# A change to a kernel

A Trainium2 kernel in raw Bass. Each change is traced through the code before it is run; then its result is given, and at the end why.

## The inputs

From the reference program:

~~~python
D_MODEL = 1024
BATCH = 1
SEQ = 512
DEPTH = 2
MEM_LEN = 256
D_MIX = D_MODEL
GLA_WIDTH = 3 * D_MIX // 8
GLA_HEADS = 4
GLA_DV = GLA_WIDTH // GLA_HEADS
GLA_DK = GLA_DV // 2
GLA_RANK = 16
GLA_TAU = 16.0
GLA_CHUNK = 64
DSA_WIDTH = 3 * D_MIX // 8
DSA_DH = 64
DSA_HEADS = DSA_WIDTH // DSA_DH
IDX_HEADS = 8
IDX_DIM = 64
TOPK_MAX = 256
Q_BLOCK = 128
CONV_CH = D_MIX - GLA_WIDTH - DSA_WIDTH
CONV_WIDTH = 31
NUM_BUCKETS = 32
MAX_DISTANCE = 128
X_HEADS = 4
X_DH = 64
N_GROUPS = 4
EXPERTS_PER_GROUP = 4
N_EXPERTS = N_GROUPS * EXPERTS_PER_GROUP
TOPK_EXPERTS = 2
D_EXPERT = 512
NORM_EPS = 1e-6
IN_SIZES = (GLA_HEADS * GLA_DK, GLA_HEADS * GLA_DK, GLA_WIDTH, GLA_RANK, GLA_WIDTH,
            DSA_WIDTH, DSA_WIDTH, DSA_WIDTH, IDX_HEADS * IDX_DIM, IDX_DIM, IDX_HEADS,
            2 * CONV_CH)
D_IN = sum(IN_SIZES)
kernel_name = "hybrid_gla_dsa_conformer_hmoe"
~~~

The reference program's inputs, by name, type and shape:

~~~text
x: float32 [1, 512, 1024]
mem: float32 [1, 256, 1024]
rel_bias: float32 [32, 6]
norm_mix: float32 [2, 1024]
w_in: float32 [2, 1024, 3416]
gla_wa2: float32 [2, 16, 192]
gla_ba: float32 [2, 192]
gla_onorm: float32 [2, 96]
dsa_qnorm: float32 [2, 64]
dsa_knorm: float32 [2, 64]
conv_w: float32 [2, 31, 256]
conv_b: float32 [2, 256]
conv_ln_g: float32 [2, 256]
conv_ln_b: float32 [2, 256]
w_out: float32 [2, 1024, 1024]
norm_x: float32 [2, 1024]
norm_mem: float32 [2, 1024]
w_cq: float32 [2, 1024, 256]
w_ckv: float32 [2, 1024, 512]
x_qnorm: float32 [2, 64]
x_knorm: float32 [2, 64]
w_co: float32 [2, 256, 1024]
norm_ffn: float32 [2, 1024]
w_rg: float32 [2, 1024, 4]
b_rg: float32 [2, 4]
w_re: float32 [2, 1024, 16]
b_re: float32 [2, 16]
w_gate: float32 [2, 16, 1024, 512]
w_up: float32 [2, 16, 1024, 512]
w_down: float32 [2, 16, 512, 1024]
~~~

## The kernel

This version passes the check below. Parts that the changes do not touch are left out, as marked.

~~~python
from contextlib import ExitStack
import concourse.bass as bass
from concourse import mybir
import numpy as np
F32 = mybir.dt.float32
I32 = mybir.dt.int32
U32 = mybir.dt.uint32
U8 = mybir.dt.uint8
F32R = mybir.dt.float32r
ALU = mybir.AluOpType
ACT = mybir.ActivationFunctionType
AX = mybir.AxisListType.X
P = 128
D, S, L, M = 1024, 512, 2, 256
KD = D // P
NT = S // P
GH, GK, GV, RANK = 4, 48, 96, 16
# ... lines 18 to 20 left out
CC, CW = 256, 31
# ... lines 22 to 32 left out
HALVES = [1, 2, 4, 8, 16, 32, 64]
NLEV = len(HALVES)
SIZES = dict(gq=GH * GK, gk=GH * GK, gv=GH * GV, lr=RANK, gr=GH * GV, dq=AH * AD, dk=AH * AD, dv=AH * AD,
             iq=IH * ID, ik=ID, iw=IH, ca=CC, cg=CC)
# ... lines 37 to 40 left out
CHUNKS = [
# ... lines 42 to 46 left out
    [(0, COL["ca"], 2 * CC)],
    [(64 * h, COL["gq"] + GK * h, 64) for h in range(GH)] + [(256 + 64 * h, COL["gk"] + GK * h, 64) for h in range(GH)],
    [(0, COL["gv"], GH * GV)],
    [(0, COL["gr"], GH * GV)],
]
LOADED = [sum(w for _, _, w in c) for c in CHUNKS]
def host_constants():
# ... lines 54 to 56 left out
    before = (p < c).astype(np.float32)
# ... lines 58 to 64 left out
    steps = np.ones((P, S), np.float32)
    steps[:, ::P] = 0.0
    tok = (p + P * np.arange(NT)[None, :]).astype(np.float32)
    gated = ((p // 64 == c[:, 0:2]) & (p % 64 < GK)).astype(np.float32)
    cf = np.concatenate([ident, same_head, before, iota, tok, steps, gated], 1)
# ... lines 70 to 75 left out
GC = GH * GV // P
# ... lines 77 to 98 left out
def program(nc, A, out):
    ctx = ExitStack()
    with ctx:
# ... lines 102 to 107 left out
        def view(t, off, *shape, rows=P):
            n = int(np.prod(shape))
            ap = t[0:rows, off:off + n]
            names = "abcd"[:len(shape)]
            if len(shape) > 1:
                ap = ap.rearrange(f"p ({' '.join(names)}) -> p {' '.join(names)}",
                                  **{names[i]: shape[i] for i in range(1, len(shape))})
            return ap
# ... lines 116 to 119 left out
        cmask = sb("cmask", [P, (NLEV + 1) * P], U8)
# ... lines 121 to 137 left out
        before, iota = cf[:, 2 * P:3 * P], cf[:, 3 * P:4 * P]
        tok = cf[:, 4 * P:4 * P + NT]
        steps = cf[:, 4 * P + NT:4 * P + NT + S]
        gated = cf[:, 4 * P + NT + S:4 * P + NT + S + 2]
        vecs = cf[:, 4 * P + NT + S + 2:]
        masks = cmask[:, :].rearrange("p (l t) -> p l t", t=P)
        psw = ctx.enter_context(nc.psum_tensor("ps", [P, 8 * 512], F32))
        ps = [psw[:, 512 * i:512 * i + 512] for i in range(8)]
# ... lines 146 to 162 left out
        sN = {n: sem(n) for n in (
            "proj_done", "proj_out", "dots_done", "heads_in", "rests_in",
            "relu_done", "relu_used", "causal_done", "conv_done", "sq_ready", "sum_done", "sums_root", "normed",
            "a_done", "sig_abs", "sig_ln", "b_ready", "lev_d", "lev_e", "lev_q", "lev_k", "lev_mm", "lev_cp", "at_zero",
# ... lines 167 to 185 left out
        def numbers(group):
            first, last = min(x.num for x in group), max(x.num for x in group)
            assert last - first + 1 == len(group), "a group of semaphores has others in between"
            return range(first, last + 1)
# ... lines 190 to 193 left out
            def do(ins, mark=None, wait=True):
                s = sN[mark] if mark else own
                count[s] = count.get(s, 0) + 1
                ins.then_inc(s, 1)
                if wait:
                    eng.wait_ge(s, count[s])
            return do
        def root(do, out, src, n, mark, wait=True):
            do(nc.scalar.activation(out, src, ACT.Sqrt, bias=epst[0:out.shape[0], :], scale=1.0 / n), mark, wait=wait)
        def inverse_roots(act, do, banks, n, summed, mark, rows=P, outs=None):
# ... lines 204 to 221 left out
        mixg = lay("mixg", [P, GH, S])
# ... lines 223 to 225 left out
        sq = lay("sq", [P, 2, S])
        rs = lay("rs", [P, 2, S])
# ... lines 228 to 258 left out
        rsw = rs[:, :, :].rearrange("p n s -> p (n s)")
# ... lines 260 to 296 left out
        def row_inverse(dve, do, t, mark=None):
            dve.wait_ge(sN["rows_root"], t + 1)
            do(nc.vector.reciprocal(small[:, 12 + t:13 + t], small[:, 4 + t:5 + t]), mark, wait=mark is None)
        def row_out(dve, do, l, t, q, mark):
            dve.wait_ge(sN["rows_tr"], 2 * t + q + 1)
            at = NPC * l + PC["gmix"] + 4 * q
            do(nc.vector.tensor_tensor(hT[:, 4 * q:4 * q + 4, P * t:P * t + P], ps[4 + q][:, :].rearrange("p (c t) -> p c t", t=P),
                                       vecs[:, at:at + 4].unsqueeze(2).to_broadcast([P, 4, P]), ALU.mult), mark, wait=False)
        def idle_products(n):
            for _ in range(n):
                nc.tensor.matmul(ps[7], ones[:, :], ones[:, 0:1].to_broadcast([P, 512]), start=True, stop=True)
# ... lines 308 to 315 left out
        block = ctx.enter_context(nc.Block())
        for l in range(L):
            def pc(name, i=0, rows=P):
                at = NPC * l + PC[name] + i
                return vecs[0:rows, at:at + 1]
            def gains(name, c, n):
                at = NPC * l + PC[name] + c
                return vecs[:, at:at + n].unsqueeze(2).to_broadcast([P, n, P])
            convw, wa2 = taps[:, l, :, :], wa2s[:, l, :, :]
            wide = [rs[:, 0, :], rs[:, 1, :], sq[:, 0, :], sq[:, 1, :]]
            ik2 = sq[:, 1, :]
            gq, gk, b = (view(arena, up + 1024 * i, 2, S) for i in range(3))
            gv = view(arena, up + 3072, NT, GH * GV)
            gr = view(arena, up + 4608, GC, S)
            AT = view(arena, up + 6656, NT, GH, P)
# ... lines 331 to 337 stand in the diff
            csig = view(arena, up + 8704 + 2 * (S + CW - 1), 2, S)
            one_head = view(arena, up + 8704 + 2 * (S + CW - 1) + 2 * S, len(HEAD_PAIRS), P)
            relu = view(scratch, 0, 4, S)
            ld, lq = (view(scratch, 1024 * i, 2, S) for i in range(2))
            lg, bm, pT = (view(scratch, 1024 * i, 2, S) for i in range(3))
            dq, dk = view(scratch, 3072, 3, S), view(scratch, 4608, 3, S)
            dv = view(scratch, 6144, NT, AH * AD)
            iq = mixg[:, :, :]
            wo = [view(arena, at * D, D) for at in WO_AT]
            wckv = view(scratch, 3072, KD, 512)
            wcq = view(arena, up + 4096, KD, 256)
            wco = view(arena, up + 6144, 2, D)
            memT = view(arena, up + 8192, KD, M)
            ckT = view(arena, up + 10240, 2, M)
            cv = view(arena, up + 10752, 2, XH * XD)
            cqT = view(arena, up + 11264, 2, S)
            mem = view(arena, 2 * SLOT + D, 2, D)
            mixgw = mixg[:, :, :].rearrange("p h s -> p (h s)")
# ... lines 356 to 373 left out
            JOBS = [(0, 0, ID + RANK + IH, "T", "ik", 0)]
# ... lines 375 to 378 left out
            JOBS += [(5, P * i, P, "T", "ca", i) for i in range(2)] + [(5, CC + P * i, P, "T", "cg", i) for i in range(2)]
            JOBS += [(6, P * i, P, "T", "gq", i) for i in range(2)] + [(6, 2 * P + P * i, P, "T", "gk", i) for i in range(2)]
            JOBS += [(7, 0, GH * GV, "tok", "gv", i) for i in range(NT)]
            JOBS += [(None, 0, P, "kt", "kt", i) for i in range(2)]
            JOBS += [(8, 0, P, "T", "gr", 0)] + [(None, 0, P, "upd", "upd", c) for c in range(3)]
            JOBS += [(8, P, P, "T", "gr", 1)] + [(None, 0, GV, "o", "o", h) for h in range(2)]
            JOBS += [(8, 2 * P, P, "T", "gr", 2)] + [(None, 0, GV, "o", "o", h) for h in range(2, GH)]
            NJ = len(JOBS)
            def k_of(chunk):
                return chunk % NSLOT
            def chunks_loaded(chunk):
                return 16 * sum(len(CHUNKS[c]) for c in range(k_of(chunk), chunk + 1, NSLOT))
            def done(name):
                return max(n for n, j in enumerate(JOBS) if j[4] == name) + 1
            DEST = dict(iq=lambda i: iq[:, i, :],
                        ca=lambda i: cin[:, i, CW - 1:], cg=lambda i: csig[:, i, :], dq=lambda i: dq[:, i, :],
                        dk=lambda i: dk[:, i, :], dv=lambda i: dv[:, i, :], gq=lambda i: gq[:, i, :],
                        gk=lambda i: gk[:, i, :], gv=lambda i: gv[:, i, :], gr=lambda i: gr[:, i, :],
                        kt=lambda i: kdecT[:, :, i, :])
            AFTER_IDX = done("iq")
            STEPS = [(i, h) for i in range(NT) for h in range(AH)]
            NS = len(STEPS)
            DOTS = [(i, h) for i in range(NT) for h in range(IH)]
# ... lines 402 to 408 stand in the diff
            def filler(names, steps):
                return sum(LENGTH[JOBS[n][4]] for n, c in parts if JOBS[n][4] in names) + sum(attention(n) for n in steps)
            parts, pace = [], 0.0
# ... lines 412 to 422 stand in the diff
                    mine.append(left.pop(0))
                    spent += LENGTH[JOBS[mine[-1][0]][4]]
                work_of.append(mine)
            def ended_in(n):
                return [j for j, c in work_of[n] if c == (KD if JOBS[j][0] is not None else 1) - 1]
            def step_of(job):
                return next(n for n in range(NS) if job in ended_in(n))
            PRODUCTS = [None] + [(v, e) for v in range(NLEV) for e in range(2)]
# ... lines 431 to 442 stand in the diff
                return range(a, b)
            def vector_us(n):
                i, h = STEPS[n]
                us = 0.55 + 0.13 * (i + 1)
                us += 2.5 if n == LEV0 + 3 else 0.0
                us += 1.5 if 0 <= n - LEV0 - 4 < BY_BLOCKS else 0.0
                us += 0.8 if 0 <= n - LEV0 - 2 < NLEV else 0.0
                us += 1.3 if 0 <= n - LEV0 < NLEV else 0.0
                us += 1.6 * len(rounds_of(n))
                us += 1.3 if n == FACTORED else 2.7 if n == FACTORED + 1 else 0.0
                us += 1.9 if n == STATES else 0.0
                return us
            def taps_spread():
                tap_us, taken, spread = 0.8, 0, {}
                pace = (sum(vector_us(n) for n in range(FIRST_TAP, LAST_TAP + 1)) + 2 * CW * tap_us) / (LAST_TAP + 1 - FIRST_TAP)
                owed = 0.0
                for n in range(FIRST_TAP, LAST_TAP + 1):
                    owed += pace - vector_us(n)
                    k = 2 * CW - taken if n == LAST_TAP else max(0, min(2 * CW - taken, int(owed / tap_us + 0.5)))
# ... lines 462 to 466 left out
            def taps_of(n):
                return TAPS.get(n, range(0))
# ... lines 469 to 471 left out
            def halves(a, half):
                return a.rearrange("p i t -> p (i t)").rearrange("p (n w) -> p n w", w=2 * half)
            @block.sync
            def _(sp):
# ... lines 476 to 485 left out
                for n in range(NSLOT, len(CHUNKS)):
                    sp.wait_ge(sN["proj_done"], max(m for m, j in enumerate(JOBS) if j[0] == n - NSLOT) + 1)
                    load_chunk(sp, l, n)
                    if n == NSLOT and l == 0:
# ... lines 490 to 495 left out
                        sp.dma_start(bfar[:, :], A["rel_bias"][NB - 1:NB, :].to_broadcast([P, AH]))\
# ... lines 497 to 503 left out
                sp.wait_ge(sN["proj_done"], done("cg"))
# ... lines 505 to 508 left out
                sp.wait_ge(sN["proj_done"], done("gv"))
                sp.dma_start(view(arena, SLOT, 4, D), w[:, GC:GC + 4, :]).then_inc(sN["wor_in"], 16)
                sp.wait_ge(sN["proj_done"], done("o"))
# ... lines 512 to 515 left out
                sp.wait_ge(sN["pv_done"], NS)
# ... lines 517 to 520 left out
            def _(pe):
# ... lines 522 to 554 left out
                def project(n, chunks=range(KD)):
                    chunk, col, width, kind, name, i = JOBS[n]
                    k = chunk % NSLOT
                    first = JOBS.index(next(j for j in JOBS if j[0] == chunk))
                    if n == first and 0 in chunks:
# ... lines 560 to 582 left out
                def update(n):
                    c = JOBS[n][5]
                    pe.wait_ge(sN["proj_out"], max(n - 1, done("kt"), done("gv")))
                    for i in range(2):
                        last = nc.tensor.matmul(ps[n % 2][:, 192 * i:192 * i + 192], kdecT[:, c, i, :],
                                                gv[:, c, 192 * i:192 * i + 192], start=True, stop=True)
                    last.then_inc(sN["proj_done"], 1)
                def head_output(n):
                    h = JOBS[n][5]
                    pe.wait_ge(sN["proj_out"], n - 1)
                    pe.wait_ge(sN["state_done"], 1)
                    pe.wait_ge(sN["factors_done"], 2)
                    pe.wait_ge(sN["lev_cp"], NP)
                    for c in range(NT):
                        o = ps[n % 2][0:GV, P * c:P * c + P]
                        last = nc.tensor.matmul(o, gv[:, c, GV * h:GV * h + GV], AT[:, c, h, :], start=True, stop=(c == 0))
                        if c:
                            last = nc.tensor.matmul(o, st[:, c - 1, h // 2, GV * (h % 2):GV * (h % 2) + GV],
                                                    qexp[:, h // 2, P * c:P * c + P], start=False, stop=True)
                    last.then_inc(sN["proj_done"], 1)
                def diagonals():
# ... lines 604 to 610 stand in the diff
                    pe.wait_ge(sN["lev_cp"], products_before(v))
                    pe.wait_ge(sN["lev_q"], v + 1)
                    pe.wait_ge(sN["lev_k"], v + 2)
                    for c in range(NT):
                        for h in range(GH):
# ... lines 616 to 622 stand in the diff
                for n in range(done("ik") + 1):
                    project(n)
                if l == 0:
                    pe.wait_ge(s_tables, 64)
                    nc.tensor.matmul(ps[4][0:AH, 0:384], small[0:NB, 56:56 + AH], onehot, start=True, stop=True)\
                      .then_inc(s_line, 1)
                pe.wait_ge(sN["proj_out"], done("ik"))
                for i in range(2):
                    nc.tensor.matmul(ps[6 + i][:, :], wa2[:, i, :], lrT, start=True, stop=True).then_inc(sN["a_done"], 1)
                for i in range(NT):
                    last = nc.tensor.transpose(ps[5][:, (RANK + IH) * i:(RANK + IH) * (i + 1)], lrwT[:, P * i:P * i + P],
                                               ident[0:RANK + IH, 0:RANK + IH])
                last.then_inc(sN["iw_t"], 1)
                for n in range(done("ik") + 1, AFTER_IDX):
                    project(n)
# ... lines 638 to 646 left out
                def head_sum(n):
                    pe.wait_ge(sN["sq_ready"], n + 1)
                    nc.tensor.matmul(ps[QK_SUMS[n]][:, :], same_head, sq[:, n % 2, :], start=True, stop=True)\
# ... lines 650 to 658 left out
                pe.wait_ge(sN["proj_out"], done("dv"))
# ... lines 660 to 674 left out
                def values(n):
                    i, h = STEPS[n]
                    pe.wait_ge(sN["pt_out"], n + 2)
                    if h == 0 and i:
                        pe.wait_ge(sN["tile_out"], i)
                    for j in range(i + 1):
                        for a in range(2):
                            last = nc.tensor.matmul(ps[3][pair_rows(a, AD), P * (h // 2):P * (h // 2) + P],
                                                    dv[:, j, AD * (h + a):AD * (h + a) + AD], pT[:, a, P * j:P * j + P],
                                                    start=(j == 0), stop=(j == i))
                            if j == i:
                                last.then_inc(sN["pv_done"], 1)
                def work(n, c):
                    kind = JOBS[n][3]
                    if kind == "kt":
                        turn_keys(n)
                    elif kind == "upd":
                        update(n)
                    elif kind == "o":
                        head_output(n)
                    else:
                        project(n, range(c, c + 1))
                logits(0)
# ... lines 698 to 709 stand in the diff
                    for job, c in work_of[n][2:]:
                        work(job, c)
                    if n == LEV0 + 2:
                        diagonals()
                    if n == MEAN:
                        pe.wait_ge(sN["conv_done"], 1)
                        for i in range(2):
                            last = nc.tensor.matmul(ps[2], ones[:, :], mixr[:, 3 + i, :], start=(i == 0), stop=(i == 1))
                        last.then_inc(sN["conv_sums"], 1)
                values(NS - 2)
                pe.wait_ge(sN["proj_out"], NJ)
                pe.wait_ge(sN["lg_out"], NS)
                pe.wait_ge(sN["squares"], GC)
                pe.wait_ge(sN["wor_in"], 32)
                for j in range(GC):
# ... lines 725 to 738 left out
            def _(act):
# ... lines 740 to 748 left out
                def evacuate(n):
                    chunk, col, width, kind, name, i = JOBS[n]
                    act.wait_ge(sN["proj_done"], n + 1)
                    if kind == "o":
                        for r, rows, c, at in head_rows(i):
                            last = nc.scalar.activation(mixg[at:at + rows, c, :], ps[n % 2][r:r + rows, :], ACT.Copy)
                        last.then_inc(sN["proj_out"], 1)
                        if i:
                            act.wait_ge(sN["proj_out"], n + 1)
                            do(nc.scalar.activation(wide[i - 1], mixg[:, i - 1, :], ACT.Square), "squares", wait=False)
                        return
                    if kind == "upd":
# ... lines 761 to 768 left out
                    if kind == "kt":
                        src = src.rearrange("p (c d) -> p c d", d=P)
                    scale = GK ** -0.5 if name == "gq" else 1.0
                    nc.scalar.activation(DEST[name](i), src, ACT.Copy, scale=scale).then_inc(sN["proj_out"], 1)
                    if name == "cg" and i == 1:
# ... lines 774 to 787 left out
                def chunk_head(m):
# ... lines 789 to 792 left out
                    if m >= 2:
                        act.wait_ge(sN["proj_done"], done(("dq", "dk")[m - 2]))
# ... lines 795 to 802 left out
                evacuate(done("ik"))
# ... lines 804 to 810 left out
                for n in range(done("ik") + 1, AFTER_IDX):
# ... lines 812 to 820 left out
                for n in range(6):
# ... lines 822 to 825 left out
                    do(nc.scalar.activation(sq[:, n % 2, :], (dq if n < 3 else dk)[:, n % 3, :], ACT.Square), "sq_ready", wait=False)
# ... lines 827 to 845 left out
                def normalise(n):
                    i, h = STEPS[n]
                    s = lg[:, n % 2, 0:P * (i + 1)]
                    act.wait_ge(sN["sum_inv"], n + 1)
                    nc.scalar.activation(s, s, ACT.Copy, scale=small[:, 16 + n % 2:17 + n % 2]).then_inc(sN["p_norm"], 1)
                def merge_blocks(v, e):
                    half = HALVES[v]
                    act.wait_ge(sN["lev_mm"], v + 2)
                    for n in range(P // (2 * half)):
                        at = 2 * half * n
                        dst = AT.rearrange("p c h t -> p (c h) t")[at:at + half, e::2, at + half:at + 2 * half]
                        src = ps[LEV_BANK[e]].rearrange("p (g n w) -> p g n w", g=2 * NT, w=half)[at:at + half, :, n, :]
                        last = nc.scalar.activation(dst, src, ACT.Copy)
                    last.then_inc(sN["lev_cp"], 1)
                def turned(n):
                    i, h = STEPS[n]
                    act.wait_ge(sN["pt_done"], n + 1)
                    if n >= 2:
                        act.wait_ge(sN["pv_done"], n - 1)
                    nc.scalar.activation(pT[:, n % 2, 0:P * (i + 1)], ps[6][:, 0:P * (i + 1)], ACT.Copy)\
                      .then_inc(sN["pt_out"], 1)
                def tile_output(i):
                    act.wait_ge(sN["pv_done"], AH * (i + 1))
                    nc.scalar.activation(mixr[:, 0:3, P * i:P * i + P], ps[3][:, 0:3 * P].rearrange("p (c t) -> p c t", t=P),
                                         ACT.Copy).then_inc(sN["tile_out"], 1)
# ... lines 871 to 877 stand in the diff
                for n in range(NS):
# ... lines 879 to 887 stand in the diff
                        for e in range(2):
                            merge_blocks(n - LEV0 - 4, e)
                    if n == FACTORED:
                        act.wait_ge(sN["el_done"], 1)
                        do(nc.scalar.activation(kdec, kdec, ACT.Exp, scale=-1.0), "decays", wait=False)
                        do(nc.scalar.activation(qexp, b, ACT.Exp), "decays", wait=False)
                    if n and n % AH == 0:
                        tile_output(n // AH - 1)
                for job in ended_in(NS - 1):
                    evacuate(job)
                act.wait_ge(sN["proj_out"], done("o"))
                for i in range(2):
                    act.wait_ge(sN["cen_done"], i + 1)
                    do(nc.scalar.activation(csq[:, i, :], mixr[:, 3 + i, :], ACT.Square), "squares", wait=False)
                tile_output(NT - 1)
                for j in range(GC):
                    act.wait_ge(sN["osum"], j + 1)
# ... lines 905 to 911 left out
                for j in range(GC):
                    do(nc.scalar.activation(gr[:, j, :], gr[:, j, :], ACT.Silu), "gr_ready", wait=False)
# ... lines 914 to 918 left out
            def _(dve):
# ... lines 920 to 955 left out
                for i in range(2):
# ... lines 957 to 959 left out
                    do(nc.vector.tensor_tensor_scan(lq[:, i, :], steps, b[:, i, :], 0.0, ALU.mult, ALU.add))
# ... lines 961 to 970 left out
                def selection(i, rounds):
                    s = sel[:, i, 0:P * (i + 1)]
                    for r in rounds:
                        do(nc.vector.max(m8[:, :], s))
                        do(nc.vector.match_replace(s, m8[:, :], s, TAKEN))
                        if r == ROUNDS - 1:
                            do(nc.vector.tensor_scalar(s, s, 0.5 * (NEG + TAKEN), FAR, ALU.is_gt, ALU.mult), "sel_done")
                for i in range(NT):
# ... lines 979 to 982 left out
                    else:
                        selection(i, range(ROUNDS_AHEAD if i == NT - 1 else ROUNDS))
# ... lines 985 to 997 left out
                                                      accum_out=small[:, 8 + n % 2:9 + n % 2]), "lg_out")
                def sum_inverse(n):
                    dve.wait_ge(sN["exp_done"], n + 1)
                    do(nc.vector.reciprocal(small[:, 16 + n % 2:17 + n % 2], small[:, 10 + n % 2:11 + n % 2]), "sum_inv", wait=False)
                def conv_tap(m):
                    i, j = m // CW, m % CW
                    o = mixr[:, 3 + i, :]
                    if j == 0:
                        dve.wait_ge(sN["proj_out"], done("cg"))
                        dve.wait_ge(sN["cg_ready"], 1)
                        do(nc.vector.tensor_tensor(cin[:, i, CW - 1:], cin[:, i, CW - 1:], csig[:, i, :], ALU.mult))
                        do(nc.vector.tensor_scalar(o, cin[:, i, 0:S], convw[:, i, 0:1], pc("cb", i), ALU.mult, ALU.add))
                    else:
                        do(nc.vector.scalar_tensor_tensor(o, cin[:, i, j:j + S], convw[:, i, j:j + 1], o, ALU.mult, ALU.add))
                def differences(v):
# ... lines 1013 to 1028 stand in the diff
                    dst = AT.rearrange("p c h t -> p (c h) t")
                    if u == 0:
                        dve.wait_ge(sN["at_zero"], 1)
                        src = ps[2][:, 0:NT * GH].unsqueeze(2).to_broadcast([P, NT * GH, P])
                        m = masks[:, NLEV, :].unsqueeze(1).to_broadcast([P, NT * GH, P])
                    else:
                        v, e = PRODUCTS[u]
                        half = HALVES[v]
                        dst = dst[:, e::2, :].rearrange("p g (n w) -> p g n w", w=2 * half)[:, :, :, half:]
                        src = ps[LEV_BANK[e]].rearrange("p (g n w) -> p g n w", g=2 * NT, w=half)
                        m = masks[:, v, :].rearrange("p (n w) -> p n w", w=2 * half)[:, :, half:].unsqueeze(1).to_broadcast([P, 2 * NT, 64 // half, half])
                    do(nc.vector.copy_predicated(dst, m, src), "lev_cp")
                def decay_to_end():
                    dve.wait_ge(sN["proj_out"], done("gk"))
                    bc = halves(b, P // 2)
                    do(nc.vector.tensor_tensor(halves(kdec, P // 2), bc, bc[:, :, P - 1:P].to_broadcast([P, 2 * NT, P]), ALU.subtract), "el_done")
                def factors():
                    dve.wait_ge(sN["decays"], 1)
                    do(nc.vector.tensor_tensor(kdec, gk, kdec, ALU.mult), "factors_done")
                    dve.wait_ge(sN["decays"], 2)
                    do(nc.vector.tensor_copy(ebl[:, :, :], qexp.rearrange("p i (c t) -> p i c t", t=P)[:, :, :, P - 1]))
                    do(nc.vector.tensor_tensor(qexp, gq, qexp, ALU.mult), "factors_done")
                def states():
                    dve.wait_ge(sN["proj_out"], done("upd"))
                    for c in range(1, 3):
                        for i in range(2):
                            do(nc.vector.scalar_tensor_tensor(st[:, c, i, :], st[:, c - 1, i, :], ebl[:, i, c:c + 1], st[:, c, i, :], ALU.mult, ALU.add),
                               "state_done" if c == 2 and i else None)
                dve.wait_ge(sN["proj_done"], done("dv"))
                do(nc.vector.memset(cin[:, :, 0:CW - 1], 0.0))
                masked(0)
                for n in range(NS):
                    sum_inverse(n)
                    if n + 1 < NS:
                        masked(n + 1)
                    if n == LEV0 + 3:
                        merge(0)
                    if 0 <= n - LEV0 - 4 < BY_BLOCKS:
                        for e in range(2):
                            merge(PRODUCTS.index((n - LEV0 - 4, e)))
                    if 0 <= n - LEV0 - 2 < NLEV:
                        level_queries(n - LEV0 - 2)
                    if n == FACTORED:
                        decay_to_end()
                    if n == FACTORED + 1:
                        factors()
                    if n == STATES:
                        states()
                    selection(NT - 1, rounds_of(n))
                    for m in taps_of(n):
                        conv_tap(m)
                    if 0 <= n - LEV0 < NLEV:
                        differences(n - LEV0)
                    if n == LAST_TAP:
                        do(nc.vector.memset(small[:, 60:61], 0.0), "conv_done")
                dve.wait_ge(sN["conv_sums"], 1)
                for i in range(2):
                    do(nc.vector.scalar_tensor_tensor(mixr[:, 3 + i, :], ps[2], -1.0 / CC, mixr[:, 3 + i, :], ALU.mult, ALU.add), "cen_done")
                for j in range(GC):
                    dve.wait_ge(sN["roots"], j + 1)
                    do(nc.vector.scalar_tensor_tensor(mixg[:, j, :], mixg[:, j, :], pc("onorm", j), wide[j], ALU.mult, ALU.mult))
                dve.wait_ge(sN["roots"], GC + 1)
                for i in range(2):
                    do(nc.vector.tensor_tensor(mixr[:, 3 + i, :], mixr[:, 3 + i, :], ps[2], ALU.mult), "cnorm")
                for j in range(GC):
                    dve.wait_ge(sN["gr_ready"], j + 1)
                    do(nc.vector.tensor_tensor(mixg[:, j, :], mixg[:, j, :], gr[:, j, :], ALU.mult), "odone")
            @block.gpsimd
            def _(gp):
# ... lines 1098 to 1108 left out
                for i in range(1, 4):
                    iq_rest(i)
                chunk_rest(0)
                if l == 0:
                    gp.wait_ge(s_toep, 64)
                    for h in range(AH):
                        do(nc.gpsimd.tensor_scalar(toep[:, h, :], toep[:, h, :], bfar[:, h:h + 1], None, ALU.subtract))
                for i in range(NT):
                    gp.wait_ge(sN["relu_used"], IH * (i + 1))
                    s = sel[:, i, P * i:P * i + P]
                    do(nc.gpsimd.affine_select(out=s, in_=s, pattern=[[-1, P]], compare_op=ALU.is_ge, fill=NEG, base=0,
                                               channel_multiplier=1), "causal_done")
                for m in range(1, len(SPLIT)):
                    chunk_rest(m)
                def level_keys(v):
# ... lines 1124 to 1130 stand in the diff
                        gp.wait_ge(sN["lg_out"], n - 1)
                    if h == 0:
                        gp.wait_ge(sN["sel_done"], i + 1)
                    near = 2 if i else 1
                    w0 = P * (i + 1 - near)
                    if w0 and h < 2:
                        do(nc.gpsimd.tensor_copy(bm[:, n % 2, 0:w0], sel[:, i, 0:w0]))
                    do(nc.gpsimd.tensor_tensor(bm[:, n % 2, w0:P * (i + 1)], sel[:, i, w0:P * (i + 1)],
                                               toep[:, h, 2 * P - P * near:2 * P], ALU.add), "bm_done")
                    if n == step_of(done("cg") - 1) + 3:
                        gp.wait_ge(sN["proj_out"], done("cg"))
# ... lines 1142 to 1148 stand in the diff
                        gp.wait_ge(sN["proj_done"], done("kt"))
                        do(nc.gpsimd.memset(st, 0.0), "at_zero")
            def part(q, j):
                n = KINDS[q][1] // 2
                return slice(n * j, n * j + n)
            def split(q, j, n):
                return (s_split[q], 2 * n + j) if q < 2 else (s_split[3 - j], n)
            def three_passes(out, a, b, n, wait_half):
                for c in range(n):
                    if c % (n // 2) == 0:
                        wait_half(2 * c // n)
                    (ah, al), (bh, bl) = a(c), b(c)
                    nc.tensor.matmul(out, ah, bh, start=(c == 0), stop=False)
                    nc.tensor.matmul(out, ah, bl, start=False, stop=False)
                    last = nc.tensor.matmul(out, al, bh, start=False, stop=(c == n - 1))
# ... lines 1164 to 1215 left out
            def _(sp):
                sp.wait_ge(sN["odone"], GC)
                sp.wait_ge(sN["conv_sums"], 2)
                sp.wait_ge(sN["bm_done"], NS)
# ... lines 1220 to 1223 left out
                sp.dma_start(rbias[:, 0:NG], layer("b_rg").to_broadcast([P, NG])).then_inc(sN["wr_in"], 16)
                sp.dma_start(rbias[:, NG:NG + E], layer("b_re").to_broadcast([P, E])).then_inc(sN["wr_in"], 16)
# ... lines 1226 to 1235 left out
            def _(pe):
                def passes(o, stationary, moving, first, stop):
                    for a, (u, w) in enumerate(((0, 0), (0, 1), (1, 0))):
                        last = nc.tensor.matmul(o, stationary[u], moving[w], start=(first and a == 0), stop=(stop and a == 2))
                    return last
                def out_project(n):
# ... lines 1242 to 1254 left out
                    for c in order[3 if n < STARTED else 0:]:
                        if n == 0:
                            pe.wait_ge(sN["odone" if c < GC else "gr_ready"], c + 1 if c < GC else c - GC + 1)
                        a = mixg[:, c, P * t:P * t + P] if c < GC else mixr[:, c - GC, P * t:P * t + P]
# ... lines 1259 to 1284 left out
                def head_sums(n):
                    pe.wait_ge(sN["sq_ready"], NORMS + n + 1)
                    nc.tensor.matmul(ps[X_SUMS[n]], same_head, sq[:, n % 2, :], start=True, stop=True)\
# ... lines 1288 to 1325 left out
                def values(t):
                    pe.wait_ge(sN["c_pto"], t + 1)
                    if t >= 2:
                        pe.wait_ge(sN["c_o"], t - 1)
                    for h in range(XH):
                        at = 2 * P * (t % 2) + P * (h // 2)
                        for j in range(2):
                            last = nc.tensor.matmul(ps[0][pair_rows(h, XD), at:at + P], cv[:, j, XD * h:XD * h + XD],
                                                    cpT[t % 2][:, j, GROUP(h), :], start=(j == 0), stop=(j == 1))
                    last.then_inc(sN["c_pv"], 1)
# ... lines 1336 to 1352 left out
                def route(t, halves=range(2)):
                    o = ps[R_BANK[t]][:, 0:NG + E]
                    for q in halves:
# ... lines 1356 to 1364 left out
                values(0)
# ... lines 1366 to 1368 left out
                values(1)
# ... lines 1370 to 1374 left out
                values(2)
# ... lines 1376 to 1379 left out
                values(3)
# ... lines 1381 to 1394 left out
                for j in range(NT):
                    last = nc.tensor.matmul(ps[5][:, E * (j + 1):NR].rearrange("p (t e) -> p t e", e=E), ones[:, :],
                                            rout[:, j:j + 1, 80:96].to_broadcast([P, NT - j, E]), start=False, stop=(j == NT - 1))
# ... lines 1398 to 1417 left out
            def _(act):
# ... lines 1419 to 1433 left out
                for t in range(NT):
                    tile = slice(P * t, P * t + P)
                    nc.scalar.activation(mix_head[:, 0:GC, tile], mixg[:, 0:GC, tile], ACT.Copy)
# ... lines 1437 to 1452 left out
                def head_squares(n, src):
# ... lines 1454 to 1456 left out
                    do(nc.scalar.activation(sq[:, n % 2, :], src, ACT.Square), "sq_ready", wait=False)
# ... lines 1458 to 1477 left out
                def turned(t):
                    act.wait_ge(sN["c_pt"], t + 1)
                    if t >= 2:
                        act.wait_ge(sN["c_pv"], t - 1)
                    do(nc.scalar.activation(cpT[t % 2].rearrange("p j h t -> p (j h t)"), psw[:, 6 * 512:8 * 512], ACT.Copy), "c_pto", wait=False)
# ... lines 1483 to 1495 left out
                turned(0)
                exps(1)
                tile_output(0)
                turned(1)
# ... lines 1500 to 1502 left out
                turned(2)
# ... lines 1504 to 1507 left out
                turned(3)
# ... lines 1509 to 1523 left out
            def _(dve):
# ... lines 1525 to 1571 left out
                def normalise(t):
                    dve.wait_ge(sN["c_exp"], t + 1)
                    do(V.reciprocal(small[:, 36:40], small[:, 28 + 4 * (t % 2):32 + 4 * (t % 2)]))
                    do(V.tensor_tensor(clg[t % 2], clg[t % 2], small[:, 36:40].unsqueeze(2).to_broadcast([P, XH, M]), ALU.mult), "c_norm")
# ... lines 1576 to 1585 left out
                normalise(0)
                row_max(1)
                normalise(1)
                row_max(2)
                add(0)
                normalise(2)
# ... lines 1592 to 1595 left out
                normalise(3)
# ... lines 1597 to 1608 left out
                def spread(ap, n):
                    return ap.to_broadcast([P, NT, n])
# ... lines 1611 to 1628 left out
                do(V.tensor_tensor(w16, el4, R(20, 24).unsqueeze(3).to_broadcast([P, NT, NG, EG]), ALU.mult))
# ... lines 1630 to 1634 left out
                def spread_groups(a):
                    return (R(20, 24).unsqueeze(3).to_broadcast([P, NT, NG, EG]), R(a, a + 4).unsqueeze(2).to_broadcast([P, NT, NG, EG]))
# ... lines 1637 to 1655 left out
                do(V.tensor_tensor(picked, hots, ranks.unsqueeze(2).to_broadcast([P, NT, 2, E]), ALU.mult), "r_one")
                do(V.tensor_tensor_scan(cum, ones[:, 0:E], nbk, 0.0, ALU.mult, ALU.add))
                w = sq[0:1, :, :].rearrange("p a b -> p (a b)")[:, 0:NBC * E].rearrange("p (b e) -> p b e", e=E)
                do(V.tensor_tensor(w, iota[0:1, 0:NBC].unsqueeze(2).to_broadcast([1, NBC, E]),
                                   cum[0:1, :].unsqueeze(1).to_broadcast([1, NBC, E]), ALU.is_ge))
# ... lines 1661 to 1667 left out
                do(V.tensor_tensor(picked, hots, exc.unsqueeze(1).unsqueeze(1).to_broadcast([P, NT, 2, E]), ALU.mult))
# ... lines 1669 to 1674 left out
                for k in range(2):
                    do(V.tensor_tensor(oneB[:, k, :, :], iota[:, 0:NBC].unsqueeze(1).to_broadcast([P, NT, NBC]),
                                       R(130 + k, 131 + k).to_broadcast([P, NT, NBC]), ALU.is_equal))
                    do(V.tensor_tensor(oneB[:, k, :, :], oneB[:, k, :, :], tok.unsqueeze(2).to_broadcast([P, NT, NBC]), ALU.mult))
                    do(V.tensor_tensor(oneP[:, k, :, :], iota.unsqueeze(1).to_broadcast([P, NT, P]),
                                       R(134 + k, 135 + k).to_broadcast([P, NT, P]), ALU.is_equal), "r_one")
# ... lines 1681 to 1689 left out
            def _(gp):
# ... lines 1691 to 1695 left out
                def mix_rests(t):
                    gp.wait_ge(sN["op_done"], t + 1)
                    tile = slice(P * t, P * t + P)
                    rest(MIX_H + t + 1, mix_rest[:, 0:GC, tile], mixg[:, 0:GC, tile], mix_head[:, 0:GC, tile], signal=False)
# ... lines 1700 to 1931 left out
            def _(dve):
# ... lines 1933 to 1937 left out
                def gated(n):
# ... lines 1939 to 1981 left out
                gated(1)
# ... lines 1983 to 1985 left out
                gated(2)
                with dve.Fori(1, last_two_out(dve)) as k:
# ... lines 1988 to 1991 left out
                    gated(k + 2)
# ... lines 1993 to 2044 left out
~~~

## The check

Each version is built for the chip and then run in the instruction-level simulator with its race detector on. The run must end, and the outputs must be finite and agree with the reference within bounds. A version can fail by a data race, a semaphore race, a deadlock, NaN or inf, wrong values, a read of memory that it has not written, or a refusal by the build. The simulator fills memory that was never written with NaN and refuses most reads of bytes that still belong to an earlier tile. The race detector takes semaphore waits and drains, with what follows from them, as order. Queue order serves between TensorE's matmuls and transposes, except in the row-tile case below; on another engine it does not order a compute instruction's write after an earlier compute instruction's read, whatever the distance. It also counts as data races, when nothing orders them, two engines on one PSUM bank and 32-partition quadrant, reads included; two matmuls from different row tiles of one tiling mode into one bank and quadrant; and two Pool instructions in which different Q7 cores both read or both write the same 16 partitions, the cores being counted from each operand's start partition. A wait on an engine's compute instruction covers its earlier compute instructions. Most reads of SBUF or PSUM bytes last written under another tensor's name are refused, padding included.

## Change 1, to the kernel above

~~~diff
--- before.py
+++ after.py
@@ -331,7 +331,7 @@
             qexp, kdecT, kdec = view(arena, 0, 2, S), view(arena, 1024, NT - 1, 2, P), view(arena, 1792, 2, S)
             st = view(arena, 2816, NT - 1, 2, 2 * GV)
             csq = view(arena, up + 6656, 2, S)
-            lev = [view(mixg[:, :, :].rearrange("p h s -> p (h s)"), 1024 * i, 2, S) for i in range(2)] + [sq[:, :, :]]
+            lev = [view(mixg[:, :, :].rearrange("p h s -> p (h s)"), 1024 * i, 2, S) for i in range(2)] + [sq[:, :, :], rs[:, :, :]]
             lrT = view(arena, up + 11776, S, rows=RANK)
             lrwT = view(arena, up + 11776, S, rows=RANK + IH)
             cin = view(arena, up + 8704, 2, S + CW - 1)
@@ -402,7 +402,7 @@
             QK_SUMS = [2, 3, 4, 5, 6, 7]
             NORMS = len(QK_SUMS)
             LENGTH = dict(ca=0.7, cg=0.7, gq=0.87, gk=0.87, gr=0.87, gv=0.65, kt=0.6, upd=0.7, o=1.5)
-            GATED, LAST_FILLED, FIRST_O = 4, 22, 19
+            GATES, GATED, LAST_FILLED, FIRST_O = 4, 9, 22, 19
             def attention(n):
                 i, h = STEPS[n]
                 return 0.3 * (i + 1) + (0.9 if 10 <= n < NLEV + 12 else 0.0)
@@ -412,11 +412,12 @@
             for n in range(BEFORE_STEPS, NJ):
                 for c in range(KD if JOBS[n][0] is not None else 1):
                     parts.append((n, c))
-            first, then = range(GATED), range(GATED, LAST_FILLED)
-            paces = [filler(("ca", "cg"), first) / len(first), filler(("gq", "gk", "gv", "kt", "gr", "upd", "o"), then) / len(then)]
+            phases = ((("ca", "cg"), range(GATES)), (("gq", "gk"), range(GATES, GATED)),
+                      (("gv", "kt", "gr", "upd", "o"), range(GATED, LAST_FILLED)))
+            paces = [filler(names, steps) / len(steps) for names, steps in phases]
             work_of, left, spent = [], list(parts), 0.0
             for n in range(NS):
-                pace += paces[n >= GATED]
+                pace += paces[(n >= GATES) + (n >= GATED)]
                 spent += attention(n)
                 mine = []
                 while left and (spent < pace or n == NS - 1) and not (JOBS[left[0][0]][4] == "o" and n < FIRST_O):
@@ -431,12 +432,12 @@
             NP = len(PRODUCTS)
             BY_BLOCKS = 5
             LEV_BANK = (2, 7)
-            LEV0 = step_of(done("gk") - 1) - 1
+            LEV0 = step_of(done("gk") - 1)
             def products_before(v):
                 return 2 * v + 1
             FACTORED = step_of(done("gk") - 1) + 1
             STATES = step_of(done("upd") - 1) + 1
-            FIRST_TAP, LAST_TAP, MEAN = step_of(done("cg") - 1) + 1, 21, 22
+            FIRST_TAP, LAST_TAP, MEAN = step_of(done("cg") - 1) + 2, 21, 22
             ROUNDS, ROUNDS_AHEAD, ROUNDS_EACH = TOPK // 8, 6, 2
             def rounds_of(n):
                 a, b = (min(ROUNDS, ROUNDS_AHEAD + ROUNDS_EACH * m) for m in (n, n + 1))
@@ -604,7 +605,7 @@
                     pe.wait_ge(sN["lev_k"], 1)
                     for c in range(NT):
                         for i in range(2):
-                            last = nc.tensor.matmul(ps[2][:, 4 * c + 2 * i:4 * c + 2 * i + 2], lev[2][:, i, P * c:P * c + P], gated,
+                            last = nc.tensor.matmul(ps[2][:, 4 * c + 2 * i:4 * c + 2 * i + 2], lev[3][:, i, P * c:P * c + P], gated,
                                                     start=True, stop=True)
                     last.then_inc(sN["lev_mm"], 1)
                 def level_products(v):
@@ -616,7 +617,7 @@
                             r = pair_rows(h, GK)
                             at = 64 * (2 * c + h // 2)
                             o = ps[LEV_BANK[h % 2]][:, at:at + 64].rearrange("p (n w) -> p n w", w=HALVES[v])
-                            k = lev[v % 3][r, h // 2, P * c:P * c + P]
+                            k = lev[v % len(lev)][r, h // 2, P * c:P * c + P]
                             q = k.rearrange("p (n w) -> p n w", w=2 * HALVES[v])[:, :, HALVES[v]:]
                             last = nc.tensor.matmul(o, k, q, start=True, stop=True)
                     last.then_inc(sN["lev_mm"], 1)
@@ -698,12 +699,14 @@
                 logits(1)
                 for n in range(NS):
                     turn(n)
+                    if n % 2 == 0 and n:
+                        values(n - 2)
+                    for job, c in work_of[n][:1]:
+                        work(job, c)
                     if n % 2 == 0 and n + 2 < NS:
                         logits(n + 2)
                         logits(n + 3)
-                    if n % 2 == 0 and n:
-                        values(n - 2)
-                    for job, c in work_of[n][:2]:
+                    for job, c in work_of[n][1:2]:
                         work(job, c)
                     if 0 <= n - LEV0 - 3 < NLEV:
                         level_products(n - LEV0 - 3)
@@ -871,7 +874,7 @@
                 def level_decays(v):
                     half = HALVES[v]
                     act.wait_ge(sN["lev_d"], v + 1)
-                    d = halves(lev[v % 3], half)
+                    d = halves(lev[v % len(lev)], half)
                     nc.scalar.activation(d[:, :, half:], d[:, :, half:], ACT.Exp)
                     do(nc.scalar.activation(d[:, :, :half], d[:, :, :half], ACT.Exp, scale=-1.0), "lev_e", wait=False)
                 exps(0)
@@ -879,9 +882,9 @@
                     normalise(n)
                     if n + 1 < NS:
                         exps(n + 1)
+                    turned(n)
                     for job in ended_in(n - 1) if n else ():
                         evacuate(job)
-                    turned(n)
                     if 0 <= n - LEV0 - 1 < NLEV:
                         level_decays(n - LEV0 - 1)
                     if BY_BLOCKS <= n - LEV0 - 4 < NLEV:
@@ -1013,16 +1016,16 @@
                     half = HALVES[v]
                     if v == 0:
                         dve.wait_ge(sN["proj_out"], done("cg"))
-                    if v >= 2:
-                        dve.wait_ge(sN["lev_mm"], v - 1)
+                    if v >= len(lev) - 1:
+                        dve.wait_ge(sN["lev_mm"], v - len(lev) + 2)
                     bv = halves(b, half)
-                    do(nc.vector.tensor_tensor(halves(lev[v % 3], half), bv, bv[:, :, half - 1:half].to_broadcast([P, 2 * S // (2 * half), 2 * half]),
+                    do(nc.vector.tensor_tensor(halves(lev[v % len(lev)], half), bv, bv[:, :, half - 1:half].to_broadcast([P, 2 * S // (2 * half), 2 * half]),
                                                ALU.subtract), "lev_d")
                 def level_queries(v):
                     half = HALVES[v]
                     dve.wait_ge(sN["proj_out"], done("gk"))
                     dve.wait_ge(sN["lev_e"], v + 1)
-                    d = halves(lev[v % 3], half)[:, :, half:]
+                    d = halves(lev[v % len(lev)], half)[:, :, half:]
                     do(nc.vector.tensor_tensor(d, halves(gq, half)[:, :, half:], d, ALU.mult), "lev_q")
                 def merge(u):
                     dve.wait_ge(sN["lev_mm"], PRODUCTS[u][0] + 2 if u else 1)
@@ -1124,7 +1127,7 @@
                     half = HALVES[v]
                     gp.wait_ge(sN["proj_out"], done("gk"))
                     gp.wait_ge(sN["lev_e"], v + 1)
-                    d = halves(lev[v % 3], half)[:, :, :half]
+                    d = halves(lev[v % len(lev)], half)[:, :, :half]
                     do(nc.gpsimd.tensor_tensor(d, halves(gk, half)[:, :, :half], d, ALU.mult), "lev_k")
                 for n, (i, h) in enumerate(STEPS):
                     if n >= 2:
@@ -1142,7 +1145,7 @@
                         do(nc.gpsimd.memset(AT, 0.0), "at_zero")
                     if n == LEV0 + 3:
                         gp.wait_ge(sN["proj_out"], done("gk"))
-                        do(nc.gpsimd.tensor_tensor(lev[2], gq, gk, ALU.mult), "lev_k")
+                        do(nc.gpsimd.tensor_tensor(lev[3], gq, gk, ALU.mult), "lev_k")
                     if 0 <= n - LEV0 - 4 < NLEV:
                         level_keys(n - LEV0 - 4)
                     if n == STATES - 1:
~~~

### Trace

1. The diff, in order.
 - `lev` gains a fourth buffer, `rs[:, :, :]`.
 - `GATES, GATED` become 4 and 9; the pacing gets three phases.
 - `LEV0` moves to gk's own step; `FIRST_TAP` moves one step later.
 - PE `diagonals` reads `lev[3]`; `level_products` indexes modulo 4.
 - PE step: `values`, one work part, then `logits`, then a second part, replacing logits, values, two parts.
 - ACT: `level_decays` indexes modulo 4; in the step loop `turned(n)` moves ahead of the `evacuate(job)` loop.
 - DVE: `differences` waits `lev_mm` for v >= 3 at v-2; `level_queries` indexes modulo 4.
 - Pool: `level_keys` indexes modulo 4; the gq*gk product goes to `lev[3]`.

2. Ring of four. For v=3, `dve.wait_ge(sN["lev_mm"], v - len(lev) + 2)` is a wait for 1, the diagonals, the only earlier ring reader of `lev[3]`. For v=4 it waits for 2, which is level 0's products, the last reader of `lev[0]`. For v=6 it waits for 4, level 2's products, the reader of `lev[2]`. The counts fit the ring.

3. Does v=2 now write `sq` too early? It no longer waits on `lev_mm`, but DVE waited `proj_out` for cg at v=0. ACT increments that after `proj_done`, which follows PE's head sums in program order, and the Trainium skill's TensorE page states that matmuls complete in program order. The earlier printed readers of `sq` are covered.

4. Does `rs` clash with `wide`? `wide[0]` and `wide[1]` are written in `evacuate` of the o jobs. Those come from `head_output`, which waits `lev_cp` at `NP`, so every level product has been read by then. The level accesses to `rs` come first. Earlier users of `rs` in the normalisations sit partly in omitted lines. Pool's wait `lg_out, n - 1` covers earlier DVE instructions.

5. Level order along the steps. `differences(v)` runs at LEV0+v, decays at +1, queries at +2, PE at +3, keys on Pool at +4. gk ends in step LEV0 and ACT evacuates it at its step LEV0+1, before the queries at LEV0+2. Pool may run ahead of PE, so `lev_k` at a later numbered step is not by itself a cycle: Pool step n needs only `lg_out` n-1.

6. The moved `turned(n)`. ACT step n is now `normalise(n)`, `exps(n + 1)`, `turned(n)`, then evacuation of `ended_in(n - 1)`. `turned(n)` begins `act.wait_ge(sN["pt_done"], n + 1)`, and PE supplies that in `turn(n)`, the first call of PE step n. So no job that ends in PE step n-1 can be evacuated until PE has left step n-1. Question: does PE inside step n-1 ever wait for such an evacuation?

7. Jobs use banks `ps[n % 2]`, and the printed waits are `pe.wait_ge(sN["proj_out"], max(n - 1, done("kt"), done("gv")))` in `update` and `pe.wait_ge(sN["proj_out"], n - 1)` in `head_output`. Each therefore waits for job n-2 to be evacuated. The danger is job n-2 ending in the same step as job n runs. Eight-part projections make that rare, but kt, upd and o have one part each. The schedule has to be run.

8. Pacing, phases one and two, taking all ca/cg parts as inside the steps (`BEFORE_STEPS` is left out). Phase one: 32 × 0.7 + 4 × 0.3 = 23.6, or 5.9 a step, eight parts in each of steps 0 to 3. Phase two: 32 × 0.87 + 2.4 = 30.24, or 6.048 a step. Parts taken in steps 4 to 8 are 7, 7, 6, 6, 6. gk ends in step 8, `LEV0` = 8, and jobs end singly in steps 5, 6, 7 and 8. No same-step wait there.

9. Phase three. Parts: gv 20.8, kt 1.2, gr 20.88, upd 2.1, o 6.0, together 50.98. Attention for steps 9 to 21 is 12.0 + 9 × 0.9 = 20.1. The rate is 71.08/13 = 5.468 a step, starting at 53.84.
 - Step 9: eight gv parts, spent 59.64.
 - Steps 10, 11, 12: six each (14, 20, 26), spent 65.04, 70.44, 76.14.
 - Step 13: five (31), spent 81.19 against 81.18.
 - Step 14: pace 86.65, start 82.99: the last gv part 83.64, kt0 84.24, kt1 84.84, then gr0 parts 85.71, 86.58, 87.45.
 - Step 15: four gr0 parts, spent 92.73.
 - Step 16: pace 97.58, start 94.53: gr0's last part 95.40, upd0 96.10, upd1 96.80, upd2 97.50, then gr1's first part.

10. Step 16 on the printed lines. Let gr0 be job g; upd0 is g+1 and upd1 is g+2. `update(g + 2)` waits `proj_out` >= g+1, which needs `evacuate(g)`. Since gr0's last part is in `work_of[16]`, ACT evacuates it at step 17, after `turned(17)`. That waits `pt_done` >= 18, which comes from PE `turn(17)`, issued only after all of step 16's work, `update(g + 2)` included. PE waits for ACT and ACT waits for PE: a closed cycle. With the old order, evacuation at ACT step 17 came before `turned(17)` and released PE.

11. Does rounding or the hidden start of the schedule undo this? An overshoot carried between phases is below one part. Separating gr0's end from upd1 needs a boundary within the 0.7 of upd0 or just before it. Even then, upd2 waits for upd0, and gr1's first part reuses upd0's bank, so the next pairs are exposed in turn.

12. Step 14 has the same shape: gv3 ends, then kt0, kt1 and gr0's start fall in one step, and kt1 reuses gv3's bank. The waits of `turn_keys` and `project` are in omitted lines, so this earlier stop is likely but not needed. The o jobs from step 19 repeat the pattern.

13. Weighing. The ring indices, the `rs` buffer and the level counts hold. The swap of `turned` and `evacuate` makes ACT wait for a PE step whose predecessor waits for that evacuation, on every schedule of the engines. The forecast is a hang in layer 0, at step 14 or at the latest near step 16, before any value is compared.

Verdict before the run: it deadlocks (chance of passing: 4 in 100).

### Result

The version deadlocked.

~~~text
DeadlockException: Deadlock detected!
simulate(): machine quiescent with 6 timeline(s) still parked — deadlock:
  Core 0: PE waits for ACT, ACT waits for PE.
  The program has branches, so an instruction said to be still to come may never run.
  Core 0: PE is stuck at I-1132 (EventSemaphore, just before kernel.py:582): proj_out (Sem130) is 26 and must be >= 27. ACT I-1795 (Activation, kernel.py:775) would add 1, but comes 2 instructions after I-1792, where ACT is stuck; 51 more instructions would add to it.
  Core 0: ACT is stuck at I-1792 (EventSemaphore, just before kernel.py:868): pt_done (Sem170) is 15 and must be >= 16. PE I-1145 (Matmult, kernel.py:674) would add 1, but comes 11 instructions after I-1132, where PE is stuck; 32 more instructions would add to it.
  Core 0: DVE is stuck at I-2610 (EventSemaphore, just before kernel.py:1000): bm_done (Sem165) is 17 and must be >= 18. PL I-2899 (TensorTensor, kernel.py:1141) would add 1, but comes 2 instructions after I-2896, where PL is stuck; 30 more instructions would add to it.
  Core 0: SP is stuck at I-139 (DMACopy, kernel.py:513): proj_done (Sem129) is 28 and must be >= 39. PE I-1135 (Matmult, kernel.py:582) would add 1, but comes 3 instructions after I-1132, where PE is stuck; 49 more instructions would add to it.
  Core 0: PL is stuck at I-2896 (Memset, kernel.py:1153): proj_done (Sem129) is 28 and must be >= 29. PE I-1135 (Matmult, kernel.py:582) would add 1, but comes 3 instructions after I-1132, where PE is stuck; 49 more instructions would add to it.
~~~

## Trying a fix

Trace step 12: job 28 (kt1) needs `proj_out` 27, the evacuation of job 26 (gv3), but ACT sits in `turned(15)` at `pt_done` 16. The swap in ACT's step loop is the fault; putting evacuation first also cures steps 10 and 11. The SP, DVE and Pool waits only follow.

~~~diff
--- before.py
+++ after.py
@@ -883,7 +883,7 @@
                     if n + 1 < NS:
                         exps(n + 1)
-                    turned(n)
                     for job in ended_in(n - 1) if n else ():
                         evacuate(job)
+                    turned(n)
                     if 0 <= n - LEV0 - 1 < NLEV:
                         level_decays(n - LEV0 - 1)
~~~

ACT now evacuates the jobs of PE step n-1 before it needs `turn(n)`. It first needs `exps(n + 1)`, whose `logits` come after only one work part; a job that ends in that part frees its bank through ACT afterwards, and the same-step waits come later still. The ring, `LEV0` and PE order stay changed. The remaining risk is a race on `rs` or `sq` against left-out lines, or a left-out wait that meets the later level steps; both seem small. Chance of passing: 86 in 100.

The patched version passed the check.

The run confirms that restoring the printed order removes the deadlock, and that no race or wrong value hid behind it; the patched version was not run on a chip. The patch cures the fault. It gives up one part of the change, the transposed probabilities copied ahead of the evacuations, and keeps the ring of four, the pacing, the shifted steps and the PE order.

## Why change 1 failed

The rule comes from the code: a wait on one engine may not stand before an instruction on which the other engine still depends to reach the signal. Before the change, evacuation came ahead of `turned(n)` in each ACT step, after `normalise(n)` and `exps(n + 1)`, so `proj_out` could rise while PE was still inside the step before, whichever jobs fell into it. The Trainium skill's hang page lists unsatisfiable semaphore waits as a cause of hangs; a chip would stop too (not run).

The trace in hindsight. The forecast of a hang was right. Step 6 asked the deciding question and step 10 closed the cycle on printed lines at step 16. The run stopped earlier, on the step 14 pair that step 12 called "likely"; that step rested on left-out waits, and the result settles it. Step 8 assumed that all ca/cg parts lie inside the steps; Pool's stop after 17 `bm_done` fits `STATES` = 17, as computed.

Step 5 is false in "needs only `lg_out` n-1": Pool also waits `sel_done` and, at particular steps, `proj_out`, `lev_e` and `proj_done`, where it parked. Step 11 is false in "gr1's first part reuses upd0's bank": gr1 is job g+4, so it shares the bank of g+2, upd1.

Step 13's reading that the ring, the `rs` buffer and the level counts hold is borne out by the patched version, which keeps them and passed. The stops at step 16 and at the o jobs were never reached in a run.

To carry over. When a wait is moved ahead of a buffer's evacuation on one engine, check whether the engine that satisfies the wait needs that evacuation first; here short jobs reusing a two-bank ring inside one step are where it closes.
